# A change to a kernel

A Trainium2 kernel in raw Bass. Each change is traced through the code before it is run; then its result is given, and at the end why.

## The inputs

From the reference program:

~~~python
D_MODEL = 1024
BATCH = 1
SEQ = 256
DEPTH = 1
GRID_W = 64
CTX_LEN = 256
N_MOD = 6
NORM_EPS = 1e-6
MIX_WIDTH = D_MODEL
RET_HEADS = 4
RET_WIDTH = MIX_WIDTH // 2
RET_DV = RET_WIDTH // RET_HEADS
RET_DK = RET_DV // 2
RET_CHUNK = 128
DIFF_HEADS = 4
DIFF_WIDTH = MIX_WIDTH - RET_WIDTH
DIFF_DV = DIFF_WIDTH // DIFF_HEADS
DIFF_D = DIFF_DV // 2
Q_BLOCK = 128
ROPE_DIM = RET_DK
ROPE_BASE = 10000.0
RET_QK_COLS = RET_HEADS * RET_DK
IN_SPLITS = (RET_QK_COLS, 2 * RET_QK_COLS, 2 * RET_QK_COLS + RET_WIDTH, 2 * RET_QK_COLS + 2 * RET_WIDTH, 2 * RET_QK_COLS + 2 * RET_WIDTH + DIFF_WIDTH, 2 * RET_QK_COLS + 2 * RET_WIDTH + 2 * DIFF_WIDTH)
IN_COLS = 2 * RET_QK_COLS + 2 * RET_WIDTH + 3 * DIFF_WIDTH
PEER_HEADS = 8
PEER_NKEYS = 128
PEER_N_EXPERTS = PEER_NKEYS * PEER_NKEYS
PEER_QDIM = 256
PEER_HALF = PEER_QDIM // 2
PEER_TOPK = 16
PEER_BLOCK = 128
MIX_WIDTH_2 = D_MODEL
MOBA_HEAD_DIM = 64
MOBA_WIDTH = MIX_WIDTH_2 // 2
MOBA_BLOCK = 256
MOBA_TOPK = 3
def setup_inputs(seed=0):
    out = dict(first_inputs(seed))
    for name, value in second_inputs(seed + 1).items():
        if name != "x":
            out[name + "_2"] = value
    return out
def setup_inputs(seed=0):
    import zlib
    import numpy as np
    out = dict(_drawn_inputs(seed))
    spreads = {}
    factors = {'norm1_g': 7.194,
     'norm2_g': 41.216,
     'ret_norm_g': 21.682,
     'diff_qk_norm_g': 5.104,
     'diff_lambda': 3.569,
     'diff_norm_g': 64.0,
     'peer_u': 2.799,
     'gdn_norm_2': 25.984,
     'final_norm_2': 8.17,
     'attn_norm_2': 8.0,
     'ffn_norm_2': 8.0}
    for name, (base, spread) in spreads.items():
        noise = np.random.default_rng([zlib.crc32(name.encode()), seed]).standard_normal(out[name].shape)
        drawn = base * np.exp(spread * noise) if base else spread * noise
        out[name] = __import__('jax').numpy.asarray(drawn.astype(out[name].dtype))
    for name, factor in factors.items():
        out[name] = (out[name] * factor).astype(out[name].dtype)
    return out
~~~

## The kernel

This version passes the check below. Parts that the changes do not touch are left out, as marked.

~~~python
import itertools
from contextlib import ExitStack
import numpy as np
import concourse.bass as bass
from concourse import mybir
P = 128
D = 1024
T = 256
NT = T // P
KD = D // P
EPS = 1e-6
RH, RK, RV = 4, 64, 128
DH, DD = 4, 64
IN1 = 3072
PH, NK, TOPK = 8, 128, 16
# ... lines 16 to 18 left out
CONV = 4
NG, EG, FF = 4, 8, 256
NE = NG * EG
LAM_INIT = 0.2
CHUNK = 2048
COLS = CHUNK // KD
# ... lines 25 to 38 left out
WSLOTS = 8
# ... lines 40 to 53 left out
CN = {}
# ... lines 55 to 57 left out
    CN[_name] = slice(_at, _at + _n)
    _at += _n
CN_N = _at
ARENA = 28928
PER = 4
ROWS = P // PER
GROUPS = NE // PER
OVER = 2
OVER_MAX = 8
# ... lines 67 to 72 stand in the diff
             for ctx in ((False, True) if n in CTX_CHUNKS else (False,))]
HEADS_FROM = 10
FIRST_CTX = next(q for q, part in enumerate(IN1_PARTS) if part[2])
def part_at(n, ctx):
    return next(q for q, part in enumerate(IN1_PARTS) if part[1:] == (n, ctx))
# ... lines 78 to 82 left out
LEVELS = 7
# ... lines 84 to 87 left out
u32 = mybir.dt.uint32
# ... lines 89 to 94 left out
    def take(self, *dims, dt=fp32):
        n = int(np.prod(dims))
        ap = self.tensor[:, self.at:self.at + n]
        self.at += n
        if dt is not fp32:
            ap = ap.bitcast(dt)
        if len(dims) > 1:
            names = "abcd"[:len(dims)]
            ap = ap.rearrange(f"p ({' '.join(names)}) -> p {' '.join(names)}",
                              **dict(zip(names, dims)))
        return ap
def bc(ap, axis, n):
    shape = list(ap.shape)
    shape.insert(axis, n)
    return ap.unsqueeze(axis).to_broadcast(shape)
def last_chunk_in(slot, before):
    return max(n for n in range(before) if n % WSLOTS == slot)
def two_blocks(nc, xT_d, ctxT_d, small_d, rows_d, const_d, masks_d, wstream_d, gate2_d, uv_d, route_d,
               moe_d, final_g_d, out_d, h4_d, y4_d):
    ctx = ExitStack()
    with ctx:
        def sb(name, n, dt=fp32):
            return ctx.enter_context(nc.sbuf_tensor(name, [P, n], dt))
        def sem(name):
            return ctx.enter_context(nc.semaphore(name))
# ... lines 120 to 125 left out
        const = sb("const", CN_N)
        tiny = Carve(sb("tiny", 1024))
        bank = [ctx.enter_context(nc.psum_tensor(f"bank{i}", [P, 512], fp32)) for i in range(8)]
        ident, ones, epsc = const[:, CN["ident"]], const[:, CN["ones"]], const[:, CN["eps"]]
# ... lines 130 to 173 left out
        GS = 8
# ... lines 175 to 190 left out
        pos = m2.take(TOPK, dt=u32)
# ... lines 192 to 228 left out
        mqT = m3.take(4, T)
        mkT = m3.take(4, T)
# ... lines 231 to 264 left out
        def gu_buf(s):
            ap = arena[:, GU5:GU5 + 2 * CHUNK] if s == 5 else \
                 arena[:, CHUNK + (s - 3) * XS:3 * CHUNK + (s - 3) * XS] if s >= 3 else \
                wring[:, s * XS:s * XS + 2 * CHUNK]
            return ap.rearrange("p (k c) -> p k c", k=KD)
        def down_buf(s):
            ap = arena[:, DOWN5:DOWN5 + CHUNK] if s == 5 else \
                 arena[:, 3 * CHUNK + (s - 3) * XS:4 * CHUNK + (s - 3) * XS] if s >= 3 else \
                wring[:, s * XS + 2 * CHUNK:(s + 1) * XS] if s < 2 else arena[:, 0:CHUNK]
            return ap.rearrange("p (f c) -> p f c", f=2)
        m4 = Carve(arena, GU5 + 2 * CHUNK)
        comb = m4.take(T)
        hotx = m4.take(NT, P)
        hid = m4.take(FF)
        hidT = m4.take(2, P)
# ... lines 280 to 282 left out
        Yx = m4.take(D)
        count0 = m4.take(T)
        count1 = m4.take(T)
        assert m4.at <= DOWN5
        m4 = Carve(arena, DOWN5 + CHUNK)
        h4 = m4.take(NT, D)
        rstd4 = m4.take(NT)
        ms4 = m4.take(NT, 2)
        ms_eps = m4.take(NT)
        XT = m4.take(KD, P)
        token_no = m4.take(NT)
        passhot = m4.take(4, PASSES)
        tags = m4.take(4, PASSES, 2)
        slot_tags = m4.take(PASSES, 2)
        tag_now = m4.take(2)
        before = m4.take(2 * NE)
        sel = m4.take(2, NT, NE)
        picked = m4.take(2, NT, NE)
        rank_in = m4.take(NT, NE)
        both_e = m4.take(2 * NE)
# ... lines 303 to 309 stand in the diff
        quot = m4.take(2, 4)
        whole_u = m4.take(4, dt=u32)
        over_u = m4.take(2, dt=u32)
        over = m4.take(1)
# ... lines 314 to 319 stand in the diff
        gm8 = m4.take(NT, 8)
        gi8 = m4.take(NT, 8, dt=u32)
# ... lines 322 to 334 left out
        squares = ended.take(NT, D)
# ... lines 336 to 380 left out
        rms_root = sem("rms_root")
# ... lines 382 to 434 left out
        moba_s = sem("moba_s")
# ... lines 436 to 439 left out
        moba_y = sem("moba_y")
        x3_ready = sem("x3_ready")
# ... lines 442 to 454 stand in the diff
        hidT_ready = sem("hidT_ready")
        comb_ready = sem("comb_ready")
        comb_done = sem("comb_done")
        y_saved = sem("y_saved")
        x4_ready = sem("x4_ready")
        gu_done = sem("gu_done")
        silu_ready = sem("silu_ready")
        hid_ready = sem("hid_ready")
        down_used = sem("down_used")
        out_ready = sem("out_ready")
        out_gone = sem("out_gone")
# ... lines 466 to 471 stand in the diff
            eng.wait_ge(chunk_here[n % WSLOTS], 16 * (n // WSLOTS + 1))
        def chunk_done(eng, n):
            eng.wait_ge(chunk_used, n + 1)
        def sums_over_features(pe, squares, nth, into=7):
            pe.wait_ge(rms_sq, nth)
            out = bank[into][:, 0:squares.shape[2]]
            for k in range(KD):
                ins = nc.tensor.matmul(out, ones, squares[:, k, :], start=k == 0, stop=k == KD - 1)
# ... lines 480 to 503 left out
        def _(sp):
            sp.dma_start(xT, xT_d).then_inc(x_here, 16)
            sp.dma_start(const[:, :], const_d).then_inc(const_here, 16)
            sp.dma_start(chT, ctxT_d).then_inc(x_here, 16)
            for n in range(WSLOTS):
                sp.dma_start(wring[:, n * CHUNK:(n + 1) * CHUNK], wstream_d[n]).then_inc(chunk_here[n], 16)
            behind = C_IN2 + 2
            full = behind // WSLOTS
            sp.wait_ge(chunk_here[WSLOTS - 1], 16)
            for n in range(WSLOTS, 3 * WSLOTS):
                s, src = n % WSLOTS, n
                if n < C_IN1 + N_IN1:
                    src = C_IN1 + IN1_ORDER[n - C_IN1]
                sp.wait_ge(chunk_used, n + 1 - WSLOTS)
                sp.dma_start(wring[:, s * CHUNK:(s + 1) * CHUNK], wstream_d[src]).then_inc(chunk_here[s], 16)
            with sp.Fori(3, full) as turn:
                for s in range(WSLOTS):
                    sp.wait_ge(chunk_used, turn * WSLOTS + (s + 1 - WSLOTS))
                    sp.dma_start(wring[:, s * CHUNK:(s + 1) * CHUNK],
                                 wstream_d[bass.ds(turn * WSLOTS + s, 1)].rearrange("a p c -> (a p) c"))\
                      .then_inc(chunk_here[s], 16)
            for n in range(full * WSLOTS, N_CHUNKS):
                if n == behind:
                    sp.wait_ge(slot_used, NT * SLOTS)
                    sp.dma_start(gate2.rearrange("p k c -> p (k c)"), gate2_d).then_inc(const_here, 16)
                    sp.dma_start(masks.rearrange("p w s n -> p (w s n)"), masks_d).then_inc(const_here, 16)
                    sp.dma_start(routeW.rearrange("p k e -> p (k e)"), route_d).then_inc(const_here, 16)
# ... lines 531 to 541 stand in the diff
                    sp.wait_ge(u1_done, 2)
                elif e == 1:
                    sp.wait_ge(chunk_used, C_OUT2 - 1)
                elif e == 2:
                    sp.wait_ge(moba_y, MH)
                    sp.wait_ge(mix_ready, NT + 1)
                elif e == 4:
# ... lines 549 to 583 stand in the diff
                    sp.wait_ge(out_ready, 2 * t + h + 1)
                    sp.dma_start(out_d[t * P:(t + 1) * P, cols], y_out[:, t, cols]).then_inc(out_gone, 16)
            sp.wait_ge(out_gone, 32 * NT)
        @block.gpsimd
        def _(pool):
            def gather(j, column):
                src = bass.IndirectOffsetOnAxis(ap=column, axis=0)
                pool.indirect_dma_start(G[:, j, :], None, uv_d, src).then_inc(gathered[j], 16)
# ... lines 592 to 610 left out
            nc.gpsimd.tensor_tensor(ident2, ident[:, 0:HALF], ident[:, HALF:P], ALU.add).then_inc(mask_ready, 1)
# ... lines 612 to 635 left out
        def _(act):
            steps = [0]
            def own(ins):
                steps[0] += 1
                ins.then_inc(act_step, 1)
                act.wait_ge(act_step, steps[0])
# ... lines 642 to 648 left out
            nc.scalar.activation(sq, xT, ACT.Square).then_inc(inputs_ready, 1)
            nc.scalar.activation(csq, chT, ACT.Square).then_inc(inputs_ready, 1)
            act.wait_ge(rms_sum, 1)
            act.wait_ge(const_here, 32)
            nc.scalar.activation(rstd.rearrange("p a t -> p (a t)"), bank[7][:, :], ACT.Sqrt,
                                 bias=epsc, scale=1.0 / D).then_inc(rms_root, 1)
# ... lines 655 to 677 left out
            def diff_exps(i):
                if i >= 1:
                    act.wait_ge(diff_a, i)
                for c in range(2):
                    act.wait_ge(diff_max, 2 * i + c + 1)
                    nc.scalar.activation(prob[:, c, :], bank[4 + c][:, :], ACT.Exp,
                                         bias=zm[:, i % 2, 1, c:c + 1], scale=DD ** -0.5,
                                         accum_out=zz[:, i % 2, c:c + 1]).then_inc(diff_exp, 1)
# ... lines 686 to 698 left out
            def ret_squares(t):
                act.wait_ge(ret_y, RH)
                for h in range(RH):
                    at = 8 * t + 4 + h
                    ins = nc.scalar.activation(proj[:, t, 2048 + h * P:2048 + (h + 1) * P],
                                               bank[(0, 7)[t]][:, h * P:(h + 1) * P], ACT.Square,
                                               accum_out=ss[:, at:at + 1])
                ins.then_inc(y_ms, 1)
            def head_roots(nth, lo, hi):
                act.wait_ge(y_ms, nth)
# ... lines 709 to 850 left out
            def in2_evac():
# ... lines 852 to 856 left out
                if n < 4:
                    dst = (mqT, mkT)[n // 2][:, 2 * (n % 2):2 * (n % 2) + 2, :]
                elif n < 6:
                    dst = mv[:, :, (n - 4) * COLS:(n - 3) * COLS]
                elif n < 12:
                    dst = cvin[:, 2 * (n - 6):2 * (n - 6) + 2, CONV - 1:]
                else:
                    dst = gz[:, :, (n - 12) * COLS:(n - 11) * COLS]
                nc.scalar.activation(dst, two, ACT.Silu if n >= 12 else ACT.Copy).then_inc(in2_out, 1)
            def conv_out(i):
# ... lines 867 to 869 left out
                if i < 4:
                    act.wait_ge(conv_silu, i + 1)
                    nc.scalar.activation(nsq[:, 2 * i:2 * i + 2, :], c, ACT.Square).then_inc(lnorm_sq, 1)
# ... lines 873 to 941 left out
            def moba_exp(h):
# ... lines 943 to 946 left out
                nc.scalar.activation(soft[:, h % 2, 0:P], b[:, 0:P], ACT.Exp, bias=m[:, 0:1], scale=MD ** -0.5,
                                     accum_out=rz[:, 0, h:h + 1])
                nc.scalar.activation(soft[:, h % 2, P:3 * P], b[:, P:3 * P], ACT.Exp, bias=m[:, 1:2],
                                     scale=MD ** -0.5, accum_out=rz[:, 1, h:h + 1]).then_inc(moba_e, 1)
# ... lines 951 to 968 left out
            def mean_root(t):
                own(nc.scalar.activation(ms_eps[:, t:t + 1], ms4[:, t, 1:2], ACT.Identity, bias=epsc, scale=1.0 / D))
                return nc.scalar.activation(rstd4[:, t:t + 1], ms4[:, t, 0:1], ACT.Sqrt, bias=ms_eps[:, t:t + 1],
                                            scale=1.0 / D)
            for h in range(2):
# ... lines 974 to 977 left out
                for t in range(NT):
                    ins = nc.scalar.activation(h4[:, t, h * 512:(h + 1) * 512], bank[4 + 2 * t + h][:, :], ACT.Square,
                                               accum_out=ms4[:, t, h:h + 1])
            own(ins)
            for t in range(NT):
                ins = mean_root(t)
            ins.then_inc(rms_root, 1)
# ... lines 985 to 989 left out
            act.wait_ge(route_exp, 1)
# ... lines 991 to 1023 stand in the diff
            steps = [0]
            def link(ins):
                steps[0] += 1
                ins.then_inc(dve_step, 1)
                dve.wait_ge(dve_step, steps[0])
            v.memset(condS, 0.0).then_inc(cond_pick, 1)
            dve.wait_ge(const_here, 32)
            v.tensor_reduce(pick_route, ident.rearrange("p (q c) -> p c q", q=2)[:, 0:NG + NE, :], AX, ALU.add)
# ... lines 1032 to 1041 left out
            dve.wait_ge(rms_root, 1)
# ... lines 1043 to 1072 left out
            v.tensor_scalar(lgL, lg, float(T), None, ALU.mult).then_inc(gam_ready, 1)
# ... lines 1074 to 1116 left out
            def turned_copy(i):
                dst = turned_views(rqT, rkT, dqT, dkT)[i]
                dve.wait_ge(turned, i + 1)
                b = bank[(3, 6)[i % 2]] if i < 6 else bank[3]
                v.tensor_copy(dst, b[:, :].rearrange("p (b t) -> p b t", b=2)).then_inc(turned_out, 1)
# ... lines 1122 to 1151 left out
            def norm_diff(t, nth):
                dve.wait_ge(y_root, nth)
# ... lines 1154 to 1450 left out
            def convolve(i):
                dve.wait_ge(in2_out, i + 1)
                for tap in range(CONV):
                    for b in (2 * i, 2 * i + 1):
                        src = cvin[:, b, tap:tap + T]
# ... lines 1456 to 1473 left out
            v.tensor_tensor(gDT, gDT, bc(const[:, CN["upper"]], 1, 8), ALU.mult).then_inc(gx_ready, 1)
# ... lines 1475 to 1545 left out
            for h in range(MH):
                b = bank[3 + h % 2]
# ... lines 1548 to 1555 stand in the diff
                 .then_inc(moba_m, 1)
                if h == 2:
# ... lines 1558 to 1587 left out
            dve.wait_ge(rms_root, 6)
# ... lines 1589 to 1613 left out
            link(v.scalar_tensor_tensor(e1, bc(gif[:, :, 0], 1, 2), float(EG),
# ... lines 1615 to 1619 left out
            places = bank[3][:, P:P + NT * NE].rearrange("p (t e) -> p t e", t=NT)
            link(v.tensor_tensor(picked, sel, bc(places, 1, 2), ALU.mult))
# ... lines 1622 to 1643 stand in the diff
            v.tensor_copy(over[0:NE], over_u[0:NE, 1:2]).then_inc(tables_ready, 1)
            link(v.tensor_scalar(whole_u, rank4, -1.0, None, ALU.add))
            link(v.tensor_scalar(quot_u[:, 0], whole_u, 5, None, ALU.logical_shift_right))
            link(v.tensor_scalar(quot_u[:, 1], whole_u, ROWS - 1, None, ALU.bitwise_and))
            link(v.tensor_copy(quot, quot_u))
            def rows_right(nth):
                dve.wait_ge(x_built, nth)
                v.tensor_tensor(XT[:, 4:8], bank[2][:, :].rearrange("p (k t) -> p k t", k=4),
                                bc(small[:, SM["g4"]][:, 4:8], 2, P), ALU.mult).then_inc(xt_ready, 1)
# ... lines 1653 to 1658 left out
            link(v.tensor_scalar(whole_u, start4, -1.0, 0.0, ALU.add, ALU.max))
            link(v.tensor_copy(spill, quot[:, 1]))
            link(v.tensor_scalar(quot_u[:, 0], whole_u, 1, None, ALU.logical_shift_right))
            link(v.tensor_scalar(quot_u[:, 1], whole_u, 1, None, ALU.bitwise_and))
            link(v.tensor_copy(quot, quot_u))
            link(v.scalar_tensor_tensor(spill, quot[:, 0], float(P), spill, ALU.mult, ALU.add))
            link(v.scalar_tensor_tensor(spill, quot[:, 1], float(ROWS), spill, ALU.mult, ALU.add))
# ... lines 1666 to 1682 stand in the diff
            link(v.reciprocal(pw[:, :, 2], pw[:, :, 2]))
            link(v.tensor_tensor(pw[:, :, 2], pw[:, :, 2], pw[:, :, 3], ALU.mult))
            link(v.tensor_tensor(pw[:, :, 3], pw[:, :, 2], pw[:, :, 1], ALU.mult))
            for c in range(2):
                hot_c = passhot[:, NT * c:NT * c + NT]
                v.tensor_tensor(tags[:, NT * c:NT * c + NT, :, 0], hot_c, bc(token_no, 2, PASSES), ALU.mult)
                ins = v.tensor_tensor(tags[:, NT * c:NT * c + NT, :, 1], hot_c, bc(pw[:, :, 2 + c], 2, PASSES), ALU.mult)
            ins.then_inc(tables_ready, 1)
            link(v.tensor_tensor(past, bc(both_e[:, 0:NE], 1, 16), bc(count0[:, 0:16], 2, NE), ALU.is_le))
# ... lines 1692 to 1726 stand in the diff
                    v.scalar_tensor_tensor(y_out[:, t, cols], bank[4 + 2 * t + h][:, :], rstd4[:, t:t + 1],
                                           final_g[:, cols], ALU.mult, ALU.mult).then_inc(out_ready, 1)
        @block.tensor
        def _(pe):
# ... lines 1731 to 1743 left out
            pe.wait_ge(rms_root, 1)
# ... lines 1745 to 1747 left out
            def turn_heads(i):
                src, at = sources[i]
# ... lines 1750 to 2073 left out
            for s in range(1, LEVELS):
                last = s == LEVELS - 1
# ... lines 2076 to 2134 left out
            def moba_scores(h):
                r = slice(MD * (h % 2), MD * (h % 2) + MD)
# ... lines 2137 to 2146 stand in the diff
                mm(bank[1][:, cols], softT[:, h % 2, 0:P], mv[:, 0, cols], start=True, stop=True)
                for k in range(2):
# ... lines 2149 to 2210 left out
            def rows_of_slots(nth):
                pe.wait_ge(hot_ready, nth)
                for k in range(KD):
                    for t in range(NT):
# ... lines 2215 to 2276 stand in the diff
    out += [dkT[:, 2 * i:2 * i + 2, 0:T] for i in range(2)]
    out += [rqT, rkT[:, :, T:2 * T], rkT[:, :, 0:T]]
    return out
def constants():
    c = np.zeros((P, CN_N), np.float32)
    p = np.arange(P)
    c[:, CN["ident"]] = np.eye(P)
# ... lines 2284 to 2311 left out
def kernel(**inputs):
# ... lines 2313 to 2323 left out
    const, masks = constants()
# ... lines 2325 to 2333 left out
    gate_up = np.stack([g["w_gate_2"][0].reshape(NE, KD, P, FF), g["w_up_2"][0].reshape(NE, KD, P, FF)], axis=3)
    gate_up = gate_up.transpose(0, 2, 1, 3, 4).reshape(NE, P, 2 * CHUNK)
    down = g["w_down_2"][0].reshape(NE, FF // P, P, D).transpose(0, 2, 1, 3).reshape(NE, P, CHUNK)
# ... lines 2337 to 2355 left out
~~~

## The check

Each version is built for the chip and then run in the instruction-level simulator with its race detector on. The run must end, and the outputs must be finite and agree with the reference within bounds. A version can fail by a data race, a semaphore race, a deadlock, NaN or inf, wrong values, a read of memory that it has not written, or a refusal by the build. The simulator fills memory that was never written with NaN and refuses most reads of bytes that still belong to an earlier tile.

## Change 1, to the kernel above

~~~diff
--- before.py
+++ after.py
@@ -67,6 +67,20 @@
 PASSES = GROUPS + OVER_MAX + 2
 XSLOTS = 6
 XORDER = [3, 1, 4, 5, 2, 0]
+LEAD = 5
+N_LEAD = LEAD * PER
+LAST = GROUPS - 1
+def load_of(e):
+    return e if e < N_LEAD else e + OVER
+def slot_of(e):
+    return XORDER[load_of(e) % XSLOTS]
+def gu_parts(e):
+    return 2 if e >= NE - 2 else 1
+def down_parts(e):
+    return 2 if e >= NE - PER else 1
+def landed(e, parts):
+    return 16 * sum(parts(d) for d in range(e + 1) if slot_of(d) == slot_of(e))
+OVER_SLOTS = [XORDER[(N_LEAD + b) % XSLOTS] for b in range(OVER)]
 IN1_ORDER = [6, 7, 8, 9, 10, 11, 0, 1, 4, 5, 2, 3]
 CTX_CHUNKS = (1, 2, 3, 8, 9, 10, 11)
 IN1_PARTS = [(place, n, ctx) for place, n in enumerate(IN1_ORDER)
@@ -303,7 +317,6 @@
         e1 = m4.take(2, NT)
         rank4 = m4.take(4)
         posd = m4.take(4)
-        posw = m4.take(4)
         spill = m4.take(4)
         start4 = m4.take(4)
         quot_u = m4.take(2, 4, dt=u32)
@@ -314,6 +327,10 @@
         past_n = m4.take(16)
         over_expert = m4.take(16, dt=u32)
         over_n = m4.take(2, dt=u32)
+        over_wait = m4.take(OVER_MAX, dt=u32)
+        over_step = m4.take(OVER_MAX)
+        pos_of = m4.take(PASSES, 4)
+        pos_now = m4.take(4)
         logit = m4.take(NT, NG + NE)
         route_fm = m4.take(T)
         pad8 = m4.take(NT, 8)
@@ -442,13 +459,11 @@
         h4_ready = sem("h4_ready")
         route_done = sem("route_done")
         route_exp = sem("route_exp")
-        route_expd = sem("route_expd")
         numbers_ready = sem("numbers_ready")
         chosen_ready = sem("chosen_ready")
         hot_ready = sem("hot_ready")
         tables_ready = sem("tables_ready")
         pass_step = sem("pass_step")
-        over_known = sem("over_known")
         x_built = sem("x_built")
         xt_ready = sem("xt_ready")
         hid_turned = sem("hid_turned")
@@ -466,6 +481,8 @@
         gathered = [sem(f"gathered{j}") for j in range(GS)]
         gu_here = [sem(f"gu_here{s}") for s in range(XSLOTS)]
         down_here = [sem(f"down_here{s}") for s in range(XSLOTS)]
+        gu_over_here = sem("gu_over_here")
+        down_over_here = sem("down_over_here")
         GATHERED = 16 * NT * SLOTS // GS
         block = ctx.enter_context(nc.Block())
         def chunk_ready(eng, n):
@@ -531,11 +548,20 @@
                 sp.wait_ge(chunk_used, n + 1 - WSLOTS)
                 s = n % WSLOTS
                 sp.dma_start(wring[:, s * CHUNK:(s + 1) * CHUNK], wstream_d[n]).then_inc(chunk_here[s], 16)
-            def gu_in(s, src):
-                sp.dma_start(gu_buf(s).rearrange("p k c -> p (k c)"), src[:, 0:2 * CHUNK]).then_inc(gu_here[s], 16)
-            def down_in(s, src):
-                sp.dma_start(down_buf(s).rearrange("p f c -> p (f c)"), src[:, 2 * CHUNK:3 * CHUNK])\
-                  .then_inc(down_here[s], 16)
+            def gu_in(e, part=None):
+                s, src = slot_of(e), moe_d[e][:, 0:2 * CHUNK]
+                dst = gu_buf(s).rearrange("p k c -> p (k c)")
+                if part is not None:
+                    half = slice(part * CHUNK, (part + 1) * CHUNK)
+                    dst, src = dst[:, half], src[:, half]
+                sp.dma_start(dst, src).then_inc(gu_here[s], 16)
+            def down_in(e, part=None):
+                s, src = slot_of(e), moe_d[e][:, 2 * CHUNK:3 * CHUNK].rearrange("p (f c) -> p f c", f=2)
+                dst = down_buf(s)
+                if part is not None:
+                    half = slice(part * 512, (part + 1) * 512)
+                    dst, src = dst[:, :, half], src[:, :, half]
+                sp.dma_start(dst, src).then_inc(down_here[s], 16)
             for e in range(XSLOTS):
                 s = XORDER[e]
                 if e == 0:
@@ -549,35 +575,52 @@
                     sp.wait_ge(chunk_used, C_OUT2 + 1)
                 elif e == 5:
                     sp.wait_ge(chunk_used, N_CHUNKS)
-                gu_in(s, moe_d[e])
-                down_in(s, moe_d[e])
-            for g in range(1, GROUPS + 1):
-                turn = range(PER * (g - 1) + XSLOTS, min(PER * g + XSLOTS, NE + OVER))
+                gu_in(e)
+                down_in(e)
+            def refill(experts, passed):
+                sp.wait_ge(gu_done, passed)
+                for e in experts:
+                    gu_in(e)
+                sp.wait_ge(down_used, passed)
+                for e in experts:
+                    down_in(e)
+            for g in range(1, LEAD):
+                refill([e for e in range(N_LEAD) if PER * (g - 1) <= e - XSLOTS < PER * g], g)
+            sp.wait_ge(tables_ready, 3)
+            n_over = sp.value_load(over_n[0:1, 0:1], min_val=1, max_val=OVER_MAX)
+            with sp.Fori(0, n_over) as i:
+                passed = sp.value_load(over_wait[0:1, bass.ds(i, 1)], min_val=LEAD - 1, max_val=LEAD + OVER_MAX)
                 srcs = []
-                for n in turn:
-                    if n < NE:
-                        srcs.append(moe_d[n])
-                    else:
-                        if n == NE:
-                            sp.wait_ge(over_known, 1)
-                        e = sp.value_load(over_expert[0:1, n - NE:n - NE + 1], min_val=0, max_val=NE - 1)
-                        srcs.append(moe_d[bass.ds(e, 1)].rearrange("a p c -> (a p) c"))
-                sp.wait_ge(gu_done, g)
-                for n, src in zip(turn, srcs):
-                    gu_in(XORDER[n % XSLOTS], src)
-                sp.wait_ge(down_used, g)
-                for n, src in zip(turn, srcs):
-                    down_in(XORDER[n % XSLOTS], src)
-            n_over = sp.value_load(over_n[0:1, 0:1], min_val=1, max_val=OVER_MAX)
-            with sp.Fori(1, n_over) as i:
                 for b in range(OVER):
                     e = sp.value_load(over_expert[0:1, bass.ds(i * OVER + b, 1)], min_val=0, max_val=NE - 1)
-                    src = moe_d[bass.ds(e, 1)].rearrange("a p c -> (a p) c")
-                    s = XORDER[(NE + b) % XSLOTS]
-                    sp.wait_ge(gu_done, i + GROUPS)
-                    gu_in(s, src)
-                    sp.wait_ge(down_used, i + GROUPS)
-                    down_in(s, src)
+                    srcs.append(moe_d[bass.ds(e, 1)].rearrange("a p c -> (a p) c"))
+                sp.wait_ge(gu_done, passed)
+                for s, src in zip(OVER_SLOTS, srcs):
+                    sp.dma_start(gu_buf(s).rearrange("p k c -> p (k c)"), src[:, 0:2 * CHUNK]).then_inc(gu_over_here, 16)
+                sp.wait_ge(down_used, passed)
+                for s, src in zip(OVER_SLOTS, srcs):
+                    sp.dma_start(down_buf(s).rearrange("p f c -> p (f c)"), src[:, 2 * CHUNK:3 * CHUNK])\
+                      .then_inc(down_over_here, 16)
+            refill([N_LEAD + j for j in range(PER)], LEAD)
+            refill([N_LEAD + PER, N_LEAD + PER + 1], n_over + LEAD)
+            last = [NE - PER + j for j in range(PER)]
+            sp.wait_ge(gu_done, n_over + (LEAD + 1))
+            for e in (last[0] - 2, last[0] - 1, last[0], last[1]):
+                gu_in(e)
+            sp.wait_ge(down_used, n_over + (LEAD + 1))
+            for e in (last[0] - 2, last[0] - 1):
+                down_in(e)
+            sp.wait_ge(gu_done, n_over + (LEAD + 2))
+            for part in range(2):
+                for e in last[2:]:
+                    gu_in(e, part)
+            for e in last[:2]:
+                down_in(e, 0)
+            sp.wait_ge(down_used, n_over + (LEAD + 2))
+            for e in last[2:]:
+                down_in(e, 0)
+            for e in last:
+                down_in(e, 1)
             for t in range(NT):
                 for h in range(2):
                     cols = slice(h * 512, (h + 1) * 512)
@@ -991,33 +1034,48 @@
             for t in range(NT):
                 nc.scalar.activation(gex[:, t], gex[:, t], ACT.Exp, scale=rstd4[:, t:t + 1])
                 ins = nc.scalar.activation(pw[:, t, 1:2], pw[:, t, 0:1], ACT.Exp, scale=rstd4[:, t:t + 1])
-            ins.then_inc(route_expd, 1)
+            ins.then_inc(rms_root, 1)
             def rows_left(nth):
                 act.wait_ge(x_built, nth)
                 for k in range(4):
                     ins = nc.scalar.activation(XT[:, k], bank[1][:, k * P:(k + 1) * P], ACT.Copy,
                                                scale=small[:, SM["g4"]][:, k:k + 1])
                 ins.then_inc(xt_ready, 1)
-            def moe_pass(p):
-                rows_left(p + 1)
+            def gate_silu(p):
                 act.wait_ge(gu_done, p + 1)
                 nc.scalar.activation(sg, bank[0][:, 0:FF], ACT.Silu).then_inc(silu_ready, 1)
+            def save_left(p):
                 act.wait_ge(down_used, p + 1)
                 nc.scalar.activation(Yx[:, 0:512], bank[1][:, :], ACT.Copy).then_inc(y_saved, 1)
-            for p in range(GROUPS):
-                moe_pass(p)
-            act.wait_ge(over_known, 1)
+            for p in range(LEAD):
+                rows_left(p + 1)
+                gate_silu(p)
+                save_left(p)
+            act.wait_ge(tables_ready, 3)
             n_over = act.value_load(over_n[0:1, 0:1], min_val=1, max_val=OVER_MAX)
             with act.Fori(0, n_over) as i:
-                moe_pass(i + GROUPS)
+                rows_left(i + (LEAD + 1))
+                gate_silu(i + LEAD)
+                save_left(i + LEAD)
+            rows_left(n_over + (LEAD + 1))
+            for g in range(LEAD, LAST):
+                gate_silu(n_over + g)
+                rows_left(n_over + (g + 2))
+                save_left(n_over + g)
+            gate_silu(n_over + LAST)
             nc.scalar.activation(lam2[:, 0:1], epsc, ACT.Sqrt)
+            def last_squares(t, h):
+                return nc.scalar.activation(squares[:, t, h * 512:(h + 1) * 512], bank[4 + 2 * t + h][:, :],
+                                            ACT.Square, accum_out=ms4[:, t, h:h + 1])
+            act.wait_ge(comb_done, n_over + GROUPS)
             for t in range(NT):
-                act.wait_ge((x4_ready, comb_done)[t], n_over + GROUPS)
-                for h in range(2):
-                    ins = nc.scalar.activation(squares[:, t, h * 512:(h + 1) * 512], bank[4 + 2 * t + h][:, :],
-                                               ACT.Square, accum_out=ms4[:, t, h:h + 1])
-                own(ins)
-                mean_root(t).then_inc(rms_root, 1)
+                last_squares(t, 0)
+            act.wait_ge(x4_ready, n_over + GROUPS)
+            own(last_squares(0, 1))
+            mean_root(0).then_inc(rms_root, 1)
+            act.wait_ge(comb_done, n_over + (GROUPS + 1))
+            own(last_squares(1, 1))
+            mean_root(1).then_inc(rms_root, 1)
         @block.vector
         def _(dve):
             v = nc.vector
@@ -1548,8 +1606,6 @@
                 if h >= 2:
                     dve.wait_ge(moba_e, h - 1)
                 dve.wait_ge(moba_s, h + 1)
-                own_block = b[:, :].rearrange("p (a b) -> p a b", a=4)[:, 0:3:2, :]
-                link(v.tensor_tensor(own_block, own_block, bc(const[:, CN["causal"]], 1, 2), ALU.add))
                 link(v.reduce_max(mx[:, h % 2, 0, 0:1], b[:, 0:P], AX))
                 link(v.reduce_max(mx[:, h % 2, 0, 1:2], b[:, P:3 * P], AX))
                 v.tensor_scalar(mx[:, h % 2, 1, :], mx[:, h % 2, 0, :], -MD ** -0.5, None, ALU.mult)\
@@ -1622,22 +1678,17 @@
             link(v.tensor_reduce(rank4, picked4, AX, ALU.add))
             link(v.scalar_tensor_tensor(posd, flat4(e1), float(ROWS), rank4, ALU.mult, ALU.add))
             link(v.scalar_tensor_tensor(posd, rank4, ROWS + 0.5, posd, ALU.is_lt, ALU.mult))
-            def slots_of_tokens(nth, steps_then, first=False):
-                if not first:
-                    dve.wait_ge(x_built, nth)
+            def slots_of_tokens(p, steps, pos):
                 for t in range(NT):
-                    ins = v.tensor_scalar(hotx[:, t], count1[:, 0:P], posd[:, t:t + 1], None, ALU.is_equal)
+                    ins = v.tensor_scalar(hotx[:, t], count1[:, 0:P], pos[:, t:t + 1], None, ALU.is_equal)
                 ins.then_inc(pass_step, 1)
-                dve.wait_ge(pass_step, steps_then)
+                dve.wait_ge(pass_step, steps)
                 for t in range(NT):
-                    ins = v.scalar_tensor_tensor(hotx[:, t], count1[:, 0:P], posd[:, NT + t:NT + t + 1], hotx[:, t],
+                    ins = v.scalar_tensor_tensor(hotx[:, t], count1[:, 0:P], pos[:, NT + t:NT + t + 1], hotx[:, t],
                                                  ALU.is_equal, ALU.add)
                 ins.then_inc(hot_ready, 1)
-                dve.wait_ge(hot_ready, nth + 1)
-                v.tensor_scalar(posd, posd, -float(P), None, ALU.add).then_inc(pass_step, 1)
-                dve.wait_ge(pass_step, steps_then + 1)
             dve.wait_ge(numbers_ready, 1)
-            slots_of_tokens(0, 1, True)
+            slots_of_tokens(0, 1, posd)
             count_e = bank[3][0:NE, P + NT * NE:P + NT * NE + 1]
             link(v.tensor_scalar(over_u[0:NE, 0:1], count_e, -1.0, 0.0, ALU.add, ALU.max))
             link(v.tensor_scalar(over_u[0:NE, 1:2], over_u[0:NE, 0:1], 5, None, ALU.logical_shift_right))
@@ -1666,17 +1717,13 @@
             link(v.tensor_scalar(spill, spill, float(GROUPS * P + 1), None, ALU.add))
             link(v.scalar_tensor_tensor(spill, rank4, ROWS + 0.5, spill, ALU.is_gt, ALU.mult))
             link(v.tensor_tensor(posd, posd, spill, ALU.add))
-            for c in range(2):
-                ins = v.tensor_scalar(posw[:, NT * c:NT * c + NT], posd[:, NT * c:NT * c + NT], float(P), None, ALU.add)
-            link(ins)
-            isover = v.tensor_scalar(whole_u, posw, -1.0, 0.0, ALU.add, ALU.max)
-            link(isover)
+            link(v.tensor_scalar(whole_u, posd, -1.0, 0.0, ALU.add, ALU.max))
             link(v.tensor_scalar(quot_u[:, 0], whole_u, 7, None, ALU.logical_shift_right))
             link(v.tensor_scalar(quot_u[:, 1], whole_u, P - 1, None, ALU.bitwise_and))
             link(v.tensor_copy(quot, quot_u))
             link(v.tensor_tensor(rowhot, bc(quot[:, 1], 2, P), bc(count0[:, 0:P], 1, 4), ALU.is_equal))
             link(v.tensor_tensor(passhot, bc(quot[:, 0], 2, PASSES), bc(count0[:, 0:PASSES], 1, 4), ALU.is_equal))
-            dve.wait_ge(route_expd, 1)
+            dve.wait_ge(rms_root, 7)
             link(v.tensor_reduce(pw[:, :, 3], gex, AX, ALU.add))
             link(v.reciprocal(pw[:, :, 3], pw[:, :, 3]))
             link(v.tensor_scalar(pw[:, :, 2], pw[:, :, 1], 1.0, None, ALU.add))
@@ -1692,35 +1739,72 @@
             link(v.tensor_reduce(past_n, past, AX, ALU.add))
             link(v.tensor_scalar(over_expert, past_n, NE - 1.0, None, ALU.min))
             link(v.tensor_scalar(over_u[:, 0:1], both_e[:, NE - 1:NE], 1.0, 2.0, ALU.add, ALU.max))
-            v.tensor_scalar(over_n[:, 0:1], over_u[:, 0:1], 1, None, ALU.logical_shift_right).then_inc(over_known, 1)
+            link(v.tensor_scalar(over_step, count0[:, 0:OVER_MAX], 1.0, LEAD - 1.0, ALU.min, ALU.add))
+            link(v.tensor_tensor(over_wait, over_step, count0[:, 0:OVER_MAX], ALU.add))
+            v.tensor_scalar(over_n[:, 0:1], over_u[:, 0:1], 1, None, ALU.logical_shift_right).then_inc(tables_ready, 1)
+            link(v.scalar_tensor_tensor(pos_of, bc(count0[:, 0:PASSES], 2, 4), -float(P), bc(posd, 1, PASSES),
+                                        ALU.mult, ALU.add))
             dve.wait_ge(route_done, 5)
             link(v.tensor_copy(slot_tags, bank[3][:, 384:384 + 2 * PASSES].rearrange("p (n a) -> p n a", a=2)))
-            def hidden_and_slots(p, tag, first=False):
-                if not first:
-                    rows_right(p + 1)
+            def hidden(p):
                 dve.wait_ge(silu_ready, p + 1)
                 v.tensor_tensor(hid, bank[0][:, FF:2 * FF], sg, ALU.mult).then_inc(hid_ready, 1)
-                if not first:
-                    dve.wait_ge(comb_done, p)
-                v.tensor_copy(tag_now, tag).then_inc(pass_step, 1)
-                dve.wait_ge(pass_step, 3 * p + 3)
-                v.tensor_scalar(comb, count1, tag_now[:, 0:1], tag_now[:, 1:2], ALU.is_equal, ALU.mult)\
-                 .then_inc(comb_ready, 1)
+            def weights_of_tokens(tag):
+                v.tensor_scalar(comb, count1, tag[:, 0:1], tag[:, 1:2], ALU.is_equal, ALU.mult).then_inc(comb_ready, 1)
+            def hidden_turned(p):
                 dve.wait_ge(hid_turned, p + 1)
                 v.tensor_copy(hidT.rearrange("p k t -> p (k t)"), bank[3][:, 0:FF]).then_inc(hidT_ready, 1)
-                slots_of_tokens(p + 1, 3 * p + 4)
+            def save_right(p):
                 dve.wait_ge(down_used, p + 1)
                 v.tensor_copy(Yx[:, 512:1024], bank[2][:, :]).then_inc(y_saved, 1)
-            for p in range(GROUPS):
-                hidden_and_slots(p, slot_tags[:, p], p == 0)
-            dve.wait_ge(over_known, 1)
+            for p in range(LEAD):
+                if p >= 1:
+                    dve.wait_ge(x_built, p)
+                    slots_of_tokens(p, p + 1, pos_of[:, p])
+                    rows_right(p + 1)
+                hidden(p)
+                if p >= 1:
+                    dve.wait_ge(comb_done, p)
+                weights_of_tokens(slot_tags[:, p])
+                hidden_turned(p)
+                save_right(p)
             n_over = dve.value_load(over_n[0:1, 0:1], min_val=1, max_val=OVER_MAX)
             with dve.Fori(0, n_over) as i:
-                hidden_and_slots(i + GROUPS, slot_tags[:, bass.ds(i + GROUPS, 1)].rearrange("p n a -> p (n a)"))
-            dve.wait_ge(comb_done, n_over + GROUPS)
+                dve.wait_ge(x_built, i + LEAD)
+                dve.wait_ge(comb_done, i + LEAD)
+                v.tensor_copy(tag_now, slot_tags[:, bass.ds(i + GROUPS, 1)].rearrange("p n a -> p (n a)"))
+                v.tensor_copy(pos_now, pos_of[:, bass.ds(i + GROUPS, 1)].rearrange("p n a -> p (n a)"))\
+                 .then_inc(pass_step, 1)
+                dve.wait_ge(pass_step, i * 2 + (LEAD + 1))
+                slots_of_tokens(i + LEAD, i * 2 + (LEAD + 2), pos_now)
+                rows_right(i + (LEAD + 1))
+                hidden(i + LEAD)
+                weights_of_tokens(tag_now)
+                hidden_turned(i + LEAD)
+                save_right(i + LEAD)
+            dve.wait_ge(x_built, n_over + LEAD)
+            slots_of_tokens(n_over + LEAD, n_over * 2 + (LEAD + 1), pos_of[:, LEAD])
+            rows_right(n_over + (LEAD + 1))
+            for g in range(LEAD, LAST):
+                dve.wait_ge(x_built, n_over + (g + 1))
+                slots_of_tokens(n_over + (g + 1), n_over * 2 + (g + 2), pos_of[:, g + 1])
+                hidden(n_over + g)
+                dve.wait_ge(comb_done, n_over + g)
+                weights_of_tokens(slot_tags[:, g])
+                rows_right(n_over + (g + 2))
+                hidden_turned(n_over + g)
+                save_right(n_over + g)
+            hidden(n_over + LAST)
+            hidden_turned(n_over + LAST)
+            dve.wait_ge(comb_done, n_over + LAST)
+            weights_of_tokens(slot_tags[:, LAST])
+            for h in range(2):
+                dve.wait_ge(down_used, n_over + (LAST + h + 1))
+                v.tensor_copy(Yx[:, h * 512:(h + 1) * 512], bank[1 + h][:, :]).then_inc(y_saved, 1)
+            dve.wait_ge(comb_done, n_over + (GROUPS + 1))
             dve.wait_ge(small_here, 32)
             for t in range(NT):
-                dve.wait_ge(rms_root, 7 + t)
+                dve.wait_ge(rms_root, 8 + t)
                 link(v.reciprocal(rstd4[:, t:t + 1], rstd4[:, t:t + 1]))
                 for h in range(2):
                     cols = slice(h * 512, (h + 1) * 512)
@@ -2137,10 +2221,11 @@
                 b = bank[3 + h % 2]
                 if h >= 2:
                     pe.wait_ge(moba_e, h - 1)
-                mm(b[:, 0:P], mqT[r, h // 2, 0:P], mkT[r, h // 2, 0:P], start=True, stop=True)
+                mm(b[:, 0:P], mqT[r, h // 2, 0:P], mkT[r, h // 2, 0:P], start=True, stop=False)
+                mm(b[:, 0:P], ident, const[:, CN["causal"]], start=False, stop=True)
                 mm(b[:, P:2 * P], mqT[r, h // 2, P:2 * P], mkT[r, h // 2, 0:P], start=True, stop=True)
-                mm(b[:, 2 * P:3 * P], mqT[r, h // 2, P:2 * P], mkT[r, h // 2, P:2 * P], start=True, stop=True)\
-                    .then_inc(moba_s, 1)
+                mm(b[:, 2 * P:3 * P], mqT[r, h // 2, P:2 * P], mkT[r, h // 2, P:2 * P], start=True, stop=False)
+                mm(b[:, 2 * P:3 * P], ident, const[:, CN["causal"]], start=False, stop=True).then_inc(moba_s, 1)
             def moba_outputs(h):
                 pe.wait_ge(moba_T_out, h + 1)
                 cols = slice(h * MD, (h + 1) * MD)
@@ -2215,62 +2300,100 @@
                         ins = mm(bank[1 + k // 4][:, (k % 4) * P:(k % 4 + 1) * P], h4[:, t, k * P:(k + 1) * P],
                                  hotx[:, t], start=t == 0, stop=t == NT - 1)
                 ins.then_inc(x_built, 1)
-            def gate_up(p, slots, nth):
-                pe.wait_ge(xt_ready, 2 * p + 2)
-                for s, n in zip(slots, nth):
-                    pe.wait_ge(gu_here[s], n)
-                for k in range(KD):
-                    for j, s in enumerate(slots):
-                        ins = mm(bank[0][ROWS * j:ROWS * (j + 1), :], XT[:, k, ROWS * j:ROWS * (j + 1)],
-                                 gu_buf(s)[:, k, :], start=k == 0, stop=k == KD - 1)
+            def gate_up(p, slots, arrived, parts=1):
+                pe.wait_ge(xt_ready, p * 2 + 2)
+                for part in range(parts):
+                    arrived(part)
+                    for k in range(part * KD // parts, (part + 1) * KD // parts):
+                        for j, s in enumerate(slots):
+                            ins = mm(bank[0][ROWS * j:ROWS * (j + 1), :], XT[:, k, ROWS * j:ROWS * (j + 1)],
+                                     gu_buf(s)[:, k, :], start=k == 0, stop=k == KD - 1)
                 ins.then_inc(gu_done, 1)
-            def down_and_back(p, slots, nth):
+            def turn_hidden(p):
                 pe.wait_ge(hid_ready, p + 1)
                 transposes(pe, bank[3], [hid[:, f * P:(f + 1) * P] for f in range(2)]).then_inc(hid_turned, 1)
                 pe.wait_ge(hidT_ready, p + 1)
-                for s, n in zip(slots, nth):
-                    pe.wait_ge(down_here[s], n)
-                for h in range(2):
-                    for f in range(2):
-                        for j, s in enumerate(slots):
-                            ins = mm(bank[1 + h][ROWS * j:ROWS * (j + 1), :], hidT[:, f, ROWS * j:ROWS * (j + 1)],
-                                     down_buf(s)[:, f, h * 512:(h + 1) * 512], start=f == 0, stop=f == 1)
-                ins.then_inc(down_used, 1)
+            def down(slots, h):
+                for f in range(2):
+                    for j, s in enumerate(slots):
+                        ins = mm(bank[1 + h][ROWS * j:ROWS * (j + 1), :], hidT[:, f, ROWS * j:ROWS * (j + 1)],
+                                 down_buf(s)[:, f, h * 512:(h + 1) * 512], start=f == 0, stop=f == 1)
+                return ins
+            def add_up(t, h):
+                return mm(bank[4 + 2 * t + h][:, :], comb[:, t * P:(t + 1) * P], Yx[:, h * 512:(h + 1) * 512],
+                          start=False, stop=False, skip_group_check=True)
             def combine(p):
                 pe.wait_ge(comb_ready, p + 1)
-                pe.wait_ge(y_saved, 2 * p + 2)
+                pe.wait_ge(y_saved, p * 2 + 2)
                 for t in range(NT):
                     for h in range(2):
-                        ins = mm(bank[4 + 2 * t + h][:, :], comb[:, t * P:(t + 1) * P], Yx[:, h * 512:(h + 1) * 512],
-                                 start=False, stop=False, skip_group_check=True)
+                        ins = add_up(t, h)
                     ins.then_inc((x4_ready, comb_done)[t], 1)
+            def gu_landed(g, before_part=0):
+                for e in range(PER * g, PER * g + PER):
+                    pe.wait_ge(gu_here[slot_of(e)], landed(e, gu_parts))
+            def down_landed(g):
+                for e in range(PER * g, PER * g + PER):
+                    pe.wait_ge(down_here[slot_of(e)], landed(e, down_parts))
+            def slots(g):
+                return [slot_of(e) for e in range(PER * g, PER * g + PER)]
             pe.wait_ge(tokens_out, 8)
-            for g in range(GROUPS):
-                slots = [XORDER[(PER * g + j) % XSLOTS] for j in range(PER)]
-                nth = [16 * ((PER * g + j) // XSLOTS + 1) for j in range(PER)]
+            for g in range(LEAD):
                 rows_of_slots(g + 1)
                 if g == 0:
                     pe.wait_ge(tables_ready, 1)
                     mm(bank[3][:, 256:256 + 2 * NE], over[0:NE].to_broadcast([NE, P]), before[0:NE, :],
                        start=True, stop=True).then_inc(route_done, 1)
-                gate_up(g, slots, nth)
+                gate_up(g, slots(g), lambda part: gu_landed(g))
                 if g == 0:
                     pe.wait_ge(tables_ready, 2)
                     for i in range(2 * NT):
                         ins = mm(bank[3][:, 384:384 + 2 * PASSES], rowhot[:, i], tags[:, i].rearrange("p n a -> p (n a)"),
                                  start=i == 0, stop=i == 2 * NT - 1)
                     ins.then_inc(route_done, 1)
-                down_and_back(g, slots, nth)
+                turn_hidden(g)
+                down_landed(g)
+                for h in range(2):
+                    ins = down(slots(g), h)
+                ins.then_inc(down_used, 1)
                 combine(g)
-            pe.wait_ge(over_known, 1)
+            pe.wait_ge(tables_ready, 3)
             n_over = pe.value_load(over_n[0:1, 0:1], min_val=1, max_val=OVER_MAX)
             with pe.Fori(0, n_over) as i:
-                slots = [XORDER[(NE + b) % XSLOTS] for b in range(OVER)]
-                nth = [i * 16 + 16 * ((NE + b) // XSLOTS + 1) for b in range(OVER)]
-                rows_of_slots(i + (GROUPS + 1))
-                gate_up(i + GROUPS, slots, nth)
-                down_and_back(i + GROUPS, slots, nth)
-                combine(i + GROUPS)
+                rows_of_slots(i + (LEAD + 1))
+                gate_up(i + LEAD, OVER_SLOTS, lambda part: pe.wait_ge(gu_over_here, i * (16 * OVER) + 16 * OVER))
+                turn_hidden(i + LEAD)
+                pe.wait_ge(down_over_here, i * (16 * OVER) + 16 * OVER)
+                for h in range(2):
+                    ins = down(OVER_SLOTS, h)
+                ins.then_inc(down_used, 1)
+                combine(i + LEAD)
+            rows_of_slots(n_over + (LEAD + 1))
+            for g in range(LEAD, LAST):
+                gate_up(n_over + g, slots(g), lambda part: gu_landed(g))
+                rows_of_slots(n_over + (g + 2))
+                turn_hidden(n_over + g)
+                pe.wait_ge(xt_ready, n_over * 2 + 2 * (g + 2))
+                down_landed(g)
+                for h in range(2):
+                    ins = down(slots(g), h)
+                ins.then_inc(down_used, 1)
+                combine(n_over + g)
+            def last_gu_landed(part):
+                for e in range(NE - PER, NE):
+                    whole = landed(e, gu_parts)
+                    pe.wait_ge(gu_here[slot_of(e)], whole - 16 if part == 0 and gu_parts(e) == 2 else whole)
+            gate_up(n_over + LAST, slots(LAST), last_gu_landed, 2)
+            turn_hidden(n_over + LAST)
+            for h in range(2):
+                for e in range(NE - PER, NE):
+                    pe.wait_ge(down_here[slot_of(e)], landed(e, down_parts) - 16 * (1 - h))
+                down(slots(LAST), h).then_inc(down_used, 1)
+                if h == 0:
+                    pe.wait_ge(comb_ready, n_over + (LAST + 1))
+                pe.wait_ge(y_saved, n_over * 2 + (2 * LAST + h + 1))
+                add_up(0, h).then_inc(x4_ready, h) if h == 1 else add_up(0, h)
+                add_up(1, h).then_inc(comb_done, 1)
 def turned_views(rqT, rkT, dqT, dkT):
     out = [dqT[:, 2 * i:2 * i + 2, :] for i in range(2)]
     out += [dkT[:, 2 * i:2 * i + 2, T:2 * T] for i in range(2)]
~~~

### Trace

1. The diff, in order.
 - Constants: LEAD=5, N_LEAD=20, LAST=7; `load_of`, `slot_of`, `gu_parts`, `down_parts`, `landed`, `OVER_SLOTS`.
 - m4 carve: `posw` goes; `over_wait`, `over_step`, `pos_of`, `pos_now` come.
 - Semaphores: `route_expd` and `over_known` go; `gu_over_here` and `down_over_here` come.
 - SP: refills, the over loop, and split loads for the last experts.
 - ACT: pass order, and last squares over banks 4 to 7.
 - DVE: the MoBA mask add goes; slot positions come from `pos_of`; new pass order.
 - PE: the mask is added by matmul in banks 3 and 4; pass order changes; the last pass is split by halves.

2. Slots. XORDER=[3,1,4,5,2,0]. Groups 0 to 4 use {3,1,4,5}, {2,0,3,1}, {4,5,2,0}, {3,1,4,5}, {2,0,3,1}. Over passes use loads 20 and 21, slots 4 and 5. Group 5 (loads 22 to 25) uses 2,0,3,1; group 6 uses 4,5,2,0; group 7 uses 3,1,4,5.

3. Is any slot overwritten early? `refill` g=1 loads e6..9 into 3,1,4,5 after pass 0. g=2 loads e10..13 into 2,0,3,1 after pass 1. g=3 loads e14..17 into 4,5,2,0 after pass 2. g=4 loads e18,19 into 3,1 after pass 3. Over turn 0 waits for min(0,1)+4+0=4, so group 3 has left slots 4 and 5. Turn 1 waits for 6, and turn 7 for 12, within max_val 13. Experts 20..23 wait for 5. Experts 24,25 wait for n_over+5, the last over pass. Gate/up of 26..29 wait for n_over+6, when group 5 has left 2,0,3,1. Gate/up of 30,31 wait for n_over+7. Down loads follow `down_used` likewise. Overwriting is closed.

4. Over semaphores. Both loads of a turn add 32 to `gu_over_here`, and PE waits for i*32+32, the full sum. The next turn's loads wait for `gu_done` of this pass. Closed, and the same holds for `down_over_here`.

5. Split loads. Slot 4's `gu_here` receives e2, e8, e14, e24 (64 in all), then both parts of e30, so `landed(30, gu_parts)`=96. SP issues `for part in range(2): for e in last[2:]: gu_in(e, part)`, with no wait between part 0 and part 1. Both parts do `.then_inc(gu_here[s], 16)` on the same semaphore. PE waits at part 0 for `whole - 16`, which is 80, then runs k=0..3 on columns 0:2048 of the flat buffer. Can 80 be reached without part 0 having landed?

6. The Trainium skill's page on DMA: Bandwidth & Descriptors says each of up to 16 engines adds its own 1 as it finishes, and that with two DMAs in flight on one semaphore, later completions can fill an earlier wait's count. It also says one queue gives no completion order across engines. Twelve increments of part 0 and four of part 1 make 80 while four engines of part 0 still write. Does another wait close this? Before the part loads SP has only `sp.wait_ge(gu_done, n_over + (LEAD + 2))`, which precedes both parts. PE's wait at 80 is its only guard for k=0..3. The suspicion stands.

7. The same occurs for slot 5, and for down. `down_in(e, 0)` for e28,29, then a `down_used` wait and e30,31, then `down_in(e, 1)` for all four. Both halves add to `down_here[s]`; PE waits for `landed(e, down_parts) - 16*(1-h)`. That `down_used` wait concerns pass n_over+6, not part 0's arrival. Four more intermediate waits are ambiguous.

8. Other pairs on these semaphores: e24 against e30 on slot 4. PE waits for 64 before group 6, and e30 is issued after `gu_done` of group 6. Closed, so only the parts are at fault.

9. `pass_step`. Passes 0 to 4 give 5. An over turn gives i*2+6 after the copies and i*2+7 in `slots_of_tokens`. After the loop it is n_over*2+5, next n_over*2+6 = LEAD+1, then g+2 gives 7 and 8. Counts agree.

10. Positions. `posd` is no longer decreased by 128, so it equals the old `posw` when `whole_u` is formed. `pos_of[n]` = posd-128n, shape [P,18,4] for both inputs. Over turn i reads row GROUPS+i, at most 15 of 18. Closed.

11. `over_n` on DVE has lost its own wait. The later `link` of `pos_of` waits for a later VectorE instruction; the PSUM page of the Trainium skill calls the VectorE queue strict FIFO, and the passing code relies on the last increment of a pair. SP, ACT and PE wait for `tables_ready` 3. `over_wait` and `over_expert` are linked before that. Closed.

12. `rms_root`: 6 as before, 7 after the route exps, 8 and 9 from the last roots; DVE waits for 6, 7, 8+t. Closed.

13. Group 5 order. PE: `gate_up`, `rows_of_slots(n_over+7)`, `turn_hidden`, then `xt_ready` for n_over*2+14, then down. DVE issues slots, hidden, weights, `rows_right`, then `hidden_turned`, so every PE wait has a supplier ahead of it. ACT overwrites XT only after `gu_done`, and DVE after `silu_ready`. Banks 1 and 2 are emptied into XT before down writes them. No cycle.

14. Last pass. `y_saved` reaches 2n_over+15 and +16, matching 2*LAST+h+1. `comb_done` ends at n_over+9 and `x4_ready` at n_over+8. ACT reads banks 4 and 6 at `comb_done` n_over+8 while PE writes 5 and 7; bank 5 waits for `x4_ready`, bank 7 for n_over+9. The banks are clean. `squares` is now written while the second down half may still read its buffers; where `ended` lies is left out, so that overlap is undecided.

15. MoBA mask. `ident.T @ causal` falls on columns 0:128 and 256:384, as the removed add did. Each group ends before the next start in that bank, so cleared bits lose nothing. The value of `causal` is left out; only an infinite one would give NaN through 0 times inf.

16. The carve grows by 88 words net (8+8+72+4-4), small; its limit line is left out.

17. Weighing. Buffers, counts and pass order close. What remains is the wait for the first half of a split load, which increments of the second half on the same semaphore can meet, on `gu_here[4]`, `gu_here[5]` and four `down_here`. It lies in the code on every schedule, and gate/up of the last group meets it first. The forecast is a semaphore race; the stale read it permits is possible only on some timings.

Verdict before the run: it fails with a semaphore race (chance of passing: 17 in 100).

### Result

The version failed with a semaphore race.

~~~text
SemaphoreRace: PE (I-9948) waits for semaphore $246 gu_here4 >= 80, which can be met by SP (I-394) (incremented it to 80) and also by SP (I-396) (incremented it to 96): on hardware the wait may pass after either.
~~~

## Trying a fix

Steps 5 to 7 found this: `gu_here4` >= 80 at PE I-9948 is met by SP I-394 (80) and by SP I-396 (96), the two parts of e30. The second parts need other counters; slots 2 and 0 have idle ones, whose last waits precede these loads.

~~~diff
--- before.py
+++ after.py
@@ -75,10 +75,8 @@
 def slot_of(e):
     return XORDER[load_of(e) % XSLOTS]
-def gu_parts(e):
-    return 2 if e >= NE - 2 else 1
-def down_parts(e):
-    return 2 if e >= NE - PER else 1
-def landed(e, parts):
-    return 16 * sum(parts(d) for d in range(e + 1) if slot_of(d) == slot_of(e))
+def spare_of(e):
+    return slot_of(NE - PER - 2 + e % 2)
+def landed(e):
+    return 16 * sum(1 for d in range(e + 1) if slot_of(d) == slot_of(e))
 OVER_SLOTS = [XORDER[(N_LEAD + b) % XSLOTS] for b in range(OVER)]
 IN1_ORDER = [6, 7, 8, 9, 10, 11, 0, 1, 4, 5, 2, 3]
@@ -555,5 +553,5 @@
                     half = slice(part * CHUNK, (part + 1) * CHUNK)
                     dst, src = dst[:, half], src[:, half]
-                sp.dma_start(dst, src).then_inc(gu_here[s], 16)
+                sp.dma_start(dst, src).then_inc(gu_here[spare_of(e) if part == 1 else s], 16)
             def down_in(e, part=None):
                 s, src = slot_of(e), moe_d[e][:, 2 * CHUNK:3 * CHUNK].rearrange("p (f c) -> p f c", f=2)
@@ -562,5 +560,5 @@
                     half = slice(part * 512, (part + 1) * 512)
                     dst, src = dst[:, :, half], src[:, :, half]
-                sp.dma_start(dst, src).then_inc(down_here[s], 16)
+                sp.dma_start(dst, src).then_inc(down_here[spare_of(e) if part == 1 else s], 16)
             for e in range(XSLOTS):
                 s = XORDER[e]
@@ -2332,8 +2330,8 @@
             def gu_landed(g, before_part=0):
                 for e in range(PER * g, PER * g + PER):
-                    pe.wait_ge(gu_here[slot_of(e)], landed(e, gu_parts))
+                    pe.wait_ge(gu_here[slot_of(e)], landed(e))
             def down_landed(g):
                 for e in range(PER * g, PER * g + PER):
-                    pe.wait_ge(down_here[slot_of(e)], landed(e, down_parts))
+                    pe.wait_ge(down_here[slot_of(e)], landed(e))
             def slots(g):
                 return [slot_of(e) for e in range(PER * g, PER * g + PER)]
@@ -2381,12 +2379,11 @@
                 combine(n_over + g)
             def last_gu_landed(part):
-                for e in range(NE - PER, NE):
-                    whole = landed(e, gu_parts)
-                    pe.wait_ge(gu_here[slot_of(e)], whole - 16 if part == 0 and gu_parts(e) == 2 else whole)
+                for e in range(NE - PER - 2 * part, NE - PER * part):
+                    pe.wait_ge(gu_here[slot_of(e)], landed(e) + 16 * part)
             gate_up(n_over + LAST, slots(LAST), last_gu_landed, 2)
             turn_hidden(n_over + LAST)
             for h in range(2):
-                for e in range(NE - PER, NE):
-                    pe.wait_ge(down_here[slot_of(e)], landed(e, down_parts) - 16 * (1 - h))
+                for e in range(NE - PER - 2 * h, NE - PER * h):
+                    pe.wait_ge(down_here[slot_of(e)], landed(e) + 32 * h)
                 down(slots(LAST), h).then_inc(down_used, 1)
                 if h == 0:
~~~

First parts now stand alone at 80 on slots 4 and 5. Second gate/up parts take the counters of slots 2 and 0 from 80 to 96. Second down parts take them from 80 to 112, a full sum of two loads. PE's waits for 80 there precede the `gu_done` and `down_used` counts that SP awaits. No semaphore is added. The main risk is the undecided place of `squares` from step 14, against the last down half. Chance of passing: 77 in 100.

The patched version passed the check.

The run confirms that the patch cures the fault in the simulator; the patched version was not run on a chip. Each awaited count is now the full sum of the loads issued so far on its semaphore. The split loads, their issue order and the start on first halves all remain, and PE awaits no load earlier than before, so no overlap is given up. The gate/up and down hunks passed together, and neither was tested alone.

## Why change 1 failed

The deciding rule is that a count below the full sum of the DMAs in flight on one semaphore names none of them as landed. The Trainium skill's page on DMA gives the reason: up to 16 engines finish independently. Before the change each load was one DMA, and PE had awaited a slot's earlier load before `gu_done` or `down_used` let SP refill it. A chip is exposed too: PE could run k = 0..3 on gate/up columns that have not landed. That timing was not run.

The trace in hindsight. The trace's forecast was right. Steps 5 and 6 decided it, and step 7 found the sibling waits on slot 5 and on the four `down_here`. The patched version's pass supports, in the simulator, the slot order of step 3, the counts of steps 9, 12 and 14, the positions of step 10, the pass order of step 13 and the mask by matmul of step 15, since the patch leaves those lines alone. It also raises no objection there on the doubts left on unseen lines: where `squares` lies (14), the value of `causal` (15) and the carve limit (16). Step 11 leaned partly on the passing code's habit for the unlinked `over_n`; the pass agrees with it.

To carry over. When a load is split into parts so that compute can start on the first, check every later part's increment of the semaphore on which the first part's intermediate count is awaited. It is safe when it is ordered after that wait, or after the increments that the wait counts; it races when it is ordered after neither. Issue order on one queue does not make that count mean the first part has landed.
